# A change to a kernel

A Trainium2 kernel in Tile. Each change is traced through the code before it is run; then its result is given, and at the end why.

## The inputs

From the reference program:

~~~python
D_MODEL = 1024
BATCH = 1
SEQ = 1024
DEPTH = 1
DEC_BATCH = 8
DEC_SEQ = 8
PAST_LEN = 8192
PAGE_SIZE = 128
SGU_WIDTH = D_MODEL
SGU_GROUPS = 4
SGU_CHUNK = 128
MLSTM_WIDTH = D_MODEL
MLSTM_HEADS = 4
MLSTM_DK = MLSTM_WIDTH // MLSTM_HEADS
MLSTM_DV = MLSTM_WIDTH // MLSTM_HEADS
MLSTM_CHUNK = 128
POOL_WIDTH = D_MODEL
POOL_WINDOWS = (2, 4, 8, 16)
POOL_GROUPS = 4
POOL_BUF = 15
N_BRANCH = 3
EPS = 1e-6
IN_SIZES = (N_BRANCH * D_MODEL, SGU_WIDTH, SGU_WIDTH, SGU_WIDTH,
            MLSTM_WIDTH, MLSTM_WIDTH, MLSTM_WIDTH, MLSTM_WIDTH, MLSTM_WIDTH,
            MLSTM_HEADS, MLSTM_HEADS, POOL_WIDTH, POOL_WIDTH)
N_IN = sum(IN_SIZES)
kernel_name = "gated_sgu_mlstm_pool_decoder_step"
_first_inputs = setup_inputs
_narrow_inputs = setup_inputs
~~~

The reference program's inputs, by name, type and shape:

~~~text
x_prompt: float32 [1, 1024, 1024]
x_sample: float32 [8, 8, 1024]
c_prompt: float32 [1, 1024]
c_sample: float32 [8, 1024]
state_mlstm_C: float32 [1, 8, 4, 256, 256]
state_mlstm_n: float32 [1, 8, 4, 256]
state_mlstm_m: float32 [1, 8, 4]
state_pool: float32 [1, 8, 15, 1024]
w_mod: float32 [1, 1024, 3072]
b_mod: float32 [1, 3072]
norm_g: float32 [1, 1024]
w_in: float32 [1, 1024, 13320]
b_if: float32 [1, 8]
sgu_ln_g: float32 [1, 1024]
sgu_ln_b: float32 [1, 1024]
w_sgu: float32 [1, 4, 128, 128]
b_sgu: float32 [1, 4, 128]
mlstm_norm_g: float32 [1, 1024]
w_pool: float32 [1, 4, 256, 256]
pool_scale: float32 [1, 1024]
w_br_a: float32 [1, 1024, 1024]
w_br_b: float32 [1, 1024, 1024]
w_br_c: float32 [1, 1024, 1024]
w_out: float32 [1, 1024, 1024]
final_norm_g: float32 [1024]
~~~

## The kernel

This version passes the check below. Parts that the changes do not touch are left out, as marked.

~~~python
import numpy as np
import concourse.bacc as bacc
import concourse.bass as bass
import concourse.tile as tile
from concourse import mybir
from concourse.bass_utils import run_bass_kernel_spmd
F32 = mybir.dt.float32
F32R = mybir.dt.float32r
AF = mybir.ActivationFunctionType
ALU = mybir.AluOpType
PSUM = bass.MemoryType.PSUM
DRAM = bass.MemoryType.DRAM
D = 1024
TP = 1024
NB = 8
TS = 64
T = TP + TS
NH = 4
KT = 8
EPS = 1e-6
NEG = -1e30
GROUPS = ((0, 364), (364, 362), (726, 362))
WINDOWS = (2, 4, 8, 16)
PB = 15
SW = 1088
QK = 2
NQ = KT // QK
PW = 264
class Stream:
    def __init__(self, kb):
        self.kb = kb
        self.queue = []
        self.loads = []
        self.nload = 0
        self.nprep = 0
        self.ahead = 4
    def add(self, src, cols=256):
        p = dict(src=src, cols=cols, hi=None, lo=None, done=0)
        self.queue.append(p)
        for q in range(NQ):
            self.loads.append([p, q, None])
        return p
    def load(self):
        if self.nload >= len(self.loads):
            return
        ent = self.loads[self.nload]
        p, q, _ = ent
        t = self.kb.wraw.tile([128, QK, PW], F32, tag="raw", name=f"raw{self.nload}")
        self.kb.nc.sync.dma_start(t[:, :, : p["cols"]], p["src"][:, q * QK : (q + 1) * QK, :])
        ent[2] = t
        self.nload += 1
    def step(self):
        if self.nprep >= len(self.loads):
            return
        while self.nload < min(self.nprep + self.ahead, len(self.loads)):
            self.load()
        p, q, t = self.loads[self.nprep]
        kb = self.kb
        n = p["cols"]
        if p["hi"] is None:
            p["hi"] = kb.wsp.tile([128, KT, PW], F32R, tag="whi", name=f"whi{self.nprep}")
            p["lo"] = kb.wsp.tile([128, KT, PW], F32R, tag="wlo", name=f"wlo{self.nprep}")
        sl = slice(q * QK, (q + 1) * QK)
        hi = p["hi"][:, sl, :n]
        kb.A.copy(hi, t[:, :, :n])
        kb.V.tensor_tensor(out=p["lo"][:, sl, :n], in0=t[:, :, :n], in1=hi.bitcast(F32), op=ALU.subtract)
        p["done"] += 1
        self.loads[self.nprep][2] = None
        self.nprep += 1
        while self.nload < min(self.nprep + self.ahead, len(self.loads)):
            self.load()
    def need(self, p):
        while p["done"] < NQ:
            self.step()
    def ahead_of(self, p):
        i = self.queue.index(p) + 1
        return i < len(self.queue) and self.queue[i]["done"] < NQ
class Builder:
    def __init__(self, tc, ins, outs):
        self.tc = tc
        self.nc = tc.nc
        self.i = ins
        self.o = outs
        self.V = tc.nc.vector
        self.A = tc.nc.scalar
        self.G = tc.nc.gpsimd
        self.PE = tc.nc.tensor
        self.S = tc.nc.sync
        self.side = []
        self.uid = 0
    def nm(self, s):
        self.uid += 1
        return f"{s}_{self.uid}"
    def slot(self, shape, dt=F32, name="s"):
        n = int(np.prod(shape[1:]))
        assert n <= SW, shape
        t = self.slots.tile([128, SW], dt, tag="s", name=self.nm(name))
        v = t[: shape[0], :n]
        if len(shape) == 3:
            v = v.rearrange("p (a b) -> p a b", b=shape[2])
        elif len(shape) == 4:
            v = v.rearrange("p (a b c) -> p a b c", b=shape[2], c=shape[3])
        return v
    def ps(self):
        return self.psum.tile([128, 512], F32, tag="ps", name=self.nm("ps"))
    def const(self, shape, name, dt=F32):
        return self.consts.tile(shape, dt, name=name)
    def cload(self, key, shape=None, src=None):
        src = self.i[key] if src is None else src
        t = self.const(list(shape or src.shape), "c_" + key)
        self.S.dma_start(t, src)
        return t
    def split(self, src, hi, lo):
        self.A.copy(hi, src)
        self.V.tensor_tensor(out=lo, in0=src, in1=hi.bitcast(F32), op=ALU.subtract)
    def rsqrt(self, y, x, t):
        self.rsqrt_start(y, x)
        self.rsqrt_end(y, x, t)
    def rsqrt_start(self, y, x):
        p, n = x.shape
        self.G.tensor_tensor(out=y, in0=x, in1=self.mhalf[:p, :n], op=ALU.pow)
    def rsqrt_end(self, y, x, t):
        self.V.scalar_tensor_tensor(out=t, in0=y, scalar=-0.5, in1=x, op0=ALU.mult, op1=ALU.mult)
        self.V.tensor_tensor(out=t, in0=t, in1=y, op=ALU.mult)
        self.V.scalar_tensor_tensor(out=y, in0=t, scalar=1.5, in1=y, op0=ALU.add, op1=ALU.mult)
    def tick(self, n=1):
        for _ in range(n):
            while self.side:
                try:
                    next(self.side[0])
                    break
                except StopIteration:
                    self.side.pop(0)
            else:
                return
    def drain(self):
        while self.side:
            self.tick()
    def prep_some(self, panel, u, total):
        want = -(-NQ * (u + 2) // max(1, total - 1))
        nxt = self.st.queue.index(panel) + 1
        if nxt < len(self.st.queue):
            p = self.st.queue[nxt]
            while p["done"] < min(NQ, want):
                self.st.step()
    def b_panel(self, panel, acts, evac, nk=KT, kouter=False, hook=None):
        self.st.need(panel)
        hi, lo = panel["hi"], panel["lo"]
        units = [(f, g) for f in range(2) for g in range(3)]
        def mms(ps, f, g, k):
            g0, n = GROUPS[g]
            ah, al = acts[k]
            fs = slice(f * 128, f * 128 + 128)
            trip = ((hi, ah), (hi, al), (lo, ah))
            for j, (w, a) in enumerate(trip):
                self.PE.matmul(ps[:, :n], w[:, k, fs], a[:, g0 : g0 + n],
                               start=(k == 0 and j == 0), stop=(k == nk - 1 and j == 2))
        if kouter:
            pss = [self.ps() for _ in units]
            for k in range(nk):
                if hook is not None:
                    hook(k)
                for (f, g), p in zip(units, pss):
                    mms(p, f, g, k)
                self.prep_some(panel, k, nk)
            for (f, g), p in zip(units, pss):
                evac(f, g, p[:, : GROUPS[g][1]])
            return
        for u, (f, g) in enumerate(units):
            p = self.ps()
            for k in range(nk):
                mms(p, f, g, k)
            evac(f, g, p[:, : GROUPS[g][1]])
            self.prep_some(panel, u, len(units))
            self.tick()
    def a_panel(self, panel, acts, stack, evac, cols=256):
        self.st.need(panel)
        hi, lo = panel["hi"], panel["lo"]
        for t in range(9):
            p = self.ps()
            if t < 8:
                ts = slice(t * 128, t * 128 + 128)
                for k in range(KT):
                    ah, al = acts[k]
                    for j, (a, w) in enumerate(((ah, hi), (ah, lo), (al, hi))):
                        self.PE.matmul(p[:, :cols], a[:, ts], w[:, k, :cols],
                                       start=(k == 0 and j == 0), stop=(k == KT - 1 and j == 2))
                evac(t, p[:, :cols])
            else:
                for k in range(KT):
                    for j, w in enumerate((hi, lo)):
                        self.PE.matmul(p[:, :cols], stack[:, k, :], w[:, k, :cols],
                                       start=(k == 0 and j == 0), stop=(k == KT - 1 and j == 1))
                r = self.tmp.tile([64, PW], F32, tag="smp", name=self.nm("smp"), bufs=2)
                self.A.copy(r[:, :cols], p[64:128, :cols])
                self.V.tensor_tensor(out=r[:, :cols], in0=r[:, :cols], in1=p[0:64, :cols], op=ALU.add)
                evac(t, r[:, :cols])
            self.prep_some(panel, t, 9)
            self.tick()
    def build(self):
        tc = self.tc
        with (
            tc.tile_pool(name="consts", bufs=1) as self.consts,
            tc.tile_pool(name="wraw", bufs=5) as self.wraw,
            tc.tile_pool(name="wsp", bufs=2) as self.wsp,
            tc.tile_pool(name="tmp", bufs=3) as self.tmp,
            tc.tile_pool(name="slots", bufs=33) as self.slots,
            tc.tile_pool(name="psum", bufs=8, space=PSUM) as self.psum,
            tc.tile_pool(name="dram", bufs=1, space=DRAM) as self.dram,
        ):
            with tc.manual_schedule():
                self.body()
    def dtile(self, shape, name):
        return self.dram.tile(shape, F32, name=name)
    def body(self):
        i = self.i
        self.st = st = Stream(self)
        pan = {}
        order = (["q"], ["va"], ["k"], ["v"], ["zb"], ["ob"])
        for (nm_,) in order:
            for n in range(4):
                g = nm_ == "zb" and n == 0
                src = i["w_zb0"] if g else i["w_in"][self.PANEL[nm_] + n]
                pan[nm_, n] = st.add(src, 264 if g else 256)
        for n in range(4):
            for nm_ in ("p", "zc"):
                pan[nm_, n] = st.add(i["w_in"][self.PANEL[nm_] + n])
        for n in range(4):
            for nm_ in ("u", "za"):
                pan[nm_, n] = st.add(i["w_in"][self.PANEL[nm_] + n])
        for n in range(12):
            pan["mg", n] = st.add(i["w_in"][self.PANEL["mg"] + n])
        for x in (2, 0, 1):
            for n in range(4):
                pan["br", x, n] = st.add(i["w_br"][x * 4 + n])
        for n in range(4):
            pan["out", n] = st.add(i["w_out"][n])
        self.pan = pan
        self.qd = self.dtile([8, 128, T], "qd")
        self.kd = self.dtile([8, 128, T], "kd")
        self.vd = self.dtile([T, D], "vd")
        self.od = self.dtile([T, D], "od")
        self.zd = self.dtile([T, D], "zd")
        self.sd = [self.dtile([128, T], f"sd{f}") for f in range(8)]
        self.yd = {x: [self.dtile([128, T], f"yd{x}_{f}") for f in range(8)] for x in (0, 2)}
        self.ybd = self.dtile([8, 128, T], "ybd")
        self.mgd = [self.dtile([128, T], f"mgd{f}") for f in range(24)]
        self.rowd = self.dtile([2, NH, T], "rowd")
        self.decd = self.dtile([NH, 16], "decd")
        self.gated = self.dtile([9, D], "gated")
        self.start()
        self.inputs_of_mixers()
        self.pool_branch()
        self.merge_gates()
        self.finish()
    def start(self):
        i, V, A, G, PE, S = self.i, self.V, self.A, self.G, self.PE, self.S
        cT = self.cload("cT")
        raws, xs = {}, []
        def ssload(k):
            if k < KT:
                raws[k] = [self.slot([128, 4, 256], name="ss") for _ in range(2)]
                for j in range(2):
                    S.dma_start(raws[k][j], i["w_ms"][k, j])
        def xload():
            k = len(xs)
            x = self.slot([128, T], name="x")
            S.dma_start(x, i["xT"][k])
            xs.append(x)
        ssload(0)
        sel = self.cload("sel")
        bmod = self.cload("bmodT")
        ng = self.cload("norm_gT")
        nss = 1
        for what in self.ORDER_DMA:
            if what == "m":
                ssload(nss)
                nss += 1
            elif what == "x":
                xload()
            else:
                self.st.load()
        self.ident = self.cload("ident")
        zero = self.zero = self.const([128, 64], "zero")
        G.memset(zero, 0.0)
        self.mhalf = self.const([128, 16], "mhalf")
        G.memset(self.mhalf, -0.5)
        ones = self.const([128, 1], "ones")
        G.memset(ones, 1.0)
        self.scs = self.slot([128, KT, 64], F32R, name="scs")
        V.tensor_copy(self.scs, zero.unsqueeze(1).to_broadcast([128, KT, 64]))
        sc = self.const([128, KT, 9], "sc")
        A.activation(sc, cT, AF.Tanh, scale=0.5)
        V.scalar_tensor_tensor(out=sc, in0=sc, scalar=1.0, in1=cT, op0=ALU.add, op1=ALU.mult)
        V.tensor_scalar(sc, sc, 0.5, None, ALU.mult)
        A.copy(self.scs[:, :, 0:9], sc)
        V.tensor_tensor(out=self.scs[:, :, 32:41], in0=sc, in1=self.scs[:, :, 0:9].bitcast(F32), op=ALU.subtract)
        am = self.const([128, KT, 9], "am")
        sm = self.const([128, KT, 9], "sm")
        xsp, xas = [], {}
        sqs = []
        smp = slice(TP, T)
        bview = lambda ap: ap.rearrange("p (b j) -> p b j", j=8)
        bcol = lambda ap: ap.unsqueeze(2).to_broadcast([128, 8, 8])
        wsp, pmod = {}, {}
        def split_mod(k):
            wsp[k] = []
            for j in range(2):
                hi = self.slot([128, 4, 256], F32R, name="ssh")
                lo = self.slot([128, 4, 256], F32R, name="ssl")
                self.split(raws[k][j], hi, lo)
                wsp[k].append((hi, lo))
            raws.pop(k)
        def mul_mod(k):
            p = pmod[k] = self.ps()
            w = wsp.pop(k)
            for kk in range(KT):
                for j in range(2):
                    PE.matmul(p[:64, :256], self.scs[:, kk, :], w[kk // 4][j][:, kk % 4, :],
                              start=(kk == 0 and j == 0), stop=(kk == KT - 1 and j == 1))
        def copy_mod(k):
            t = self.tmp.tile([64, PW], F32, tag="smp", name=self.nm("smp"), bufs=2)
            A.copy(t[:, :256], pmod[k][:64, :256])
            pmod[k] = t
        def turn_mod(k):
            t = pmod.pop(k)
            p = self.ps()
            for j in range(2):
                PE.matmul(p[:, j * 16 : j * 16 + 9], t[:, j * 128 : j * 128 + 128], sel, start=True, stop=True)
            V.tensor_scalar(sm[:, k, :], p[:, 0:9], bmod[:, 0, k : k + 1], None, ALU.add)
            V.tensor_scalar(am[:, k, :], p[:, 16:25], bmod[:, 1, k : k + 1], ng[:, k : k + 1], ALU.add, ALU.mult)
        def scale_x(k):
            x = xs[k]
            xa = xas[k] = self.slot([128, T], name="xa")
            V.tensor_scalar(xa[:, :TP], x[:, :TP], am[:, k, 0:1], None, ALU.mult)
            V.tensor_tensor(out=bview(xa[:, smp]), in0=bview(x[:, smp]), in1=bcol(am[:, k, 1:9]), op=ALU.mult)
            hi = self.slot([128, T], F32R, name="xhi")
            lo = self.slot([128, T], F32R, name="xlo")
            xsp.append((hi, lo))
            A.copy(hi, xa)
        def low_x(k):
            V.tensor_tensor(out=xsp[k][1], in0=xas[k], in1=xsp[k][0].bitcast(F32), op=ALU.subtract)
        def square(k):
            x = xs[k]
            xs[k] = None
            sq = self.slot([128, T], name="sq") if k else None
            if k == 0:
                sqs.append(self.slot([128, T], name="acc"))
                A.activation(sqs[0], x, AF.Square)
            else:
                A.activation(sq, x, AF.Square)
                G.tensor_tensor(out=sqs[0], in0=sqs[0], in1=sq, op=ALU.add)
        rs = self.const([128, 9], "rs")
        rb = self.slot([128, T], name="rb")
        def rms_sum():
            p = self.ps()
            for t in range(9):
                m = 128 if t < 8 else 64
                PE.matmul(p[:m, t : t + 1], sqs[0][:, t * 128 : t * 128 + m], ones, start=True, stop=True)
            ms = self.const([128, 9], "ms")
            rt = self.const([128, 9], "rt")
            V.memset(ms, 1.0)
            V.tensor_scalar(ms[:, :8], p[:, :8], 1.0 / D, EPS, ALU.mult, ALU.add)
            V.tensor_scalar(ms[:64, 8:9], p[:64, 8:9], 1.0 / D, EPS, ALU.mult, ALU.add)
            self.rsqrt(rs, ms, rt)
        def rms_rows():
            for b in range(3):
                p = self.ps()
                n = 0
                for t in range(4 * b, min(9, 4 * b + 4)):
                    m = 128 if t < 8 else 64
                    PE.matmul(p[:, n : n + m], rs[:m, t : t + 1].to_broadcast([m, 128]), self.ident[:m, :m],
                              start=True, stop=True)
                    n += m
                A.copy(rb[:, b * 512 : b * 512 + n], p[:, :n])
        def mms(w, sums, k):
            ah, al = xsp[k]
            for part in (0, 1):
                for u in range(6):
                    f, (g0, n) = u // 3, GROUPS[u % 3]
                    fs = slice(f * 128, f * 128 + 128)
                    for j, (ww, a) in enumerate(((1, al),) if part else ((1, ah), (0, ah))):
                        PE.matmul(sums[u][:, :n], w["hi" if ww else "lo"][:, k, fs], a[:, g0 : g0 + n],
                                  start=(k == 0 and part == 0 and j == 0), stop=(k == KT - 1 and part == 1))
        self.h = []
        self.hs = self.slot([128, KT, 128], F32R, name="hstack")
        def h_scale(k):
            if k < KT:
                x = xas[k]
                (V, G)[k % 2].tensor_tensor(out=x, in0=x, in1=rb, op=ALU.mult)
        def make_h(k):
            if k >= KT:
                return
            x = xas.pop(k)
            V.tensor_tensor(out=bview(x[:, smp]), in0=bview(x[:, smp]), in1=bcol(sm[:, k, 1:9]), op=ALU.add)
            hh = self.slot([128, T], F32R, name="hhi")
            hl = self.slot([128, T], F32R, name="hlo")
            A.activation(hh[:, :TP], x[:, :TP], AF.Identity, bias=sm[:, k, 0:1])
            A.copy(hh[:, smp], x[:, smp])
            h_scale(k + 2)
            V.scalar_tensor_tensor(out=hl[:, :TP], in0=x[:, :TP], scalar=sm[:, k, 0:1], in1=hh[:, :TP].bitcast(F32),
                                   op0=ALU.add, op1=ALU.subtract)
            V.tensor_tensor(out=hl[:, smp], in0=x[:, smp], in1=hh[:, smp].bitcast(F32), op=ALU.subtract)
            G.tensor_copy(self.hs[:, k, 0:64], hh[:, smp].bitcast(F32))
            G.tensor_copy(self.hs[:, k, 64:128], hl[:, smp].bitcast(F32))
            self.h.append((hh, hl))
        def shift_mm(w):
            p = self.ps()
            for k in range(KT):
                for j in ("hi", "lo"):
                    PE.matmul(p[:64, :256], self.scs2[:, k, :], w[j][:, k, :256],
                              start=(k == 0 and j == "hi"), stop=(k == KT - 1 and j == "lo"))
            t = self.tmp.tile([64, PW], F32, tag="smp", name=self.nm("smp"), bufs=2)
            A.copy(t[:, :256], p[:64, :256])
            return t
        def shift_turn(t):
            p = self.ps()
            for j in range(2):
                PE.matmul(p[:, j * 16 : j * 16 + 9], t[:, j * 128 : j * 128 + 128], sel, start=True, stop=True)
            sw = self.tmp.tile([128, 2, 9], F32, tag="sw", name=self.nm("sw"), bufs=2)
            V.tensor_copy(sw, p[:, 0:32].rearrange("p (f x) -> p f x", x=16)[:, :, 0:9])
            return sw
        def raw_rows(sums):
            rows = [self.slot([128, T], name="row") for _ in range(2)]
            for u in range(6):
                f, (g0, n) = u // 3, GROUPS[u % 3]
                if u % 2:
                    V.tensor_copy(rows[f][:, g0 : g0 + n], sums[u][:, :n])
                else:
                    A.copy(rows[f][:, g0 : g0 + n], sums[u][:, :n])
            return rows
        def finish_rows(n, rows, sw, f):
            r = rows[f]
            G.tensor_tensor(out=r, in0=r, in1=rb, op=ALU.mult)
            A.activation(r[:, :TP], r[:, :TP], AF.Identity, bias=sw[:, f, 0:1])
            V.tensor_tensor(out=bview(r[:, smp]), in0=bview(r[:, smp]), in1=bcol(sw[:, f, 1:9]), op=ALU.add)
            G.dma_start(self.qd[2 * n + f], r)
        w0, w1 = self.pan["q", 0], self.pan["q", 1]
        sums = [self.ps() for _ in range(6)]
        seq = self.ORDER_PE
        nxt = {"m": 0, "x": 0}
        todo = list(seq)
        ready = []
        def prepare():
            if not todo:
                return
            what = todo.pop(0)
            k = nxt[what]
            nxt[what] += 1
            if what == "m":
                split_mod(k)
            else:
                scale_x(k)
            ready.append((what, k))
        prepare()
        prepare()
        V.tensor_scalar(bmod[:, 1, :], bmod[:, 1, :], 1.0, None, ALU.add)
        turned = 0
        while ready:
            what, k = ready.pop(0)
            if what == "m":
                mul_mod(k)
                copy_mod(k)
                if k:
                    turn_mod(k - 1)
                    turned = k
                prepare()
            else:
                low_x(k)
                if turned == KT - 1:
                    turn_mod(KT - 1)
                    turned = KT
                prepare()
                square(k)
                self.st.step()
                mms(w0, sums, k)
        self.scs2 = self.slot([128, KT, 64], F32R, name="scs2")
        V.tensor_copy(self.scs2, zero.unsqueeze(1).to_broadcast([128, KT, 64]))
        A.copy(self.scs2[:, :, 0:9], sm)
        V.tensor_tensor(out=self.scs2[:, :, 32:41], in0=sm, in1=self.scs2[:, :, 0:9].bitcast(F32), op=ALU.subtract)
        rows = raw_rows(sums)
        sums = [self.ps() for _ in range(6)]
        sw = []
        for k in range(KT):
            mms(w1, sums, k)
            if k == 1:
                t = shift_mm(w0)
            if k == 2:
                sw.append(shift_turn(t))
                rms_sum()
            if k == 3:
                rms_rows()
            if k > 3:
                self.st.step()
        t = shift_mm(w1)
        sw.append(shift_turn(t))
        for f in range(2):
            finish_rows(0, rows, sw[0], f)
        rows = raw_rows(sums)
        for f in range(2):
            finish_rows(1, rows, sw[1], f)
        h_scale(0)
        h_scale(1)
        for k in range(KT):
            xsp[k] = None
            make_h(k)
        self.side = [self.gen_gate()]
        self.b_panel(self.pan["q", 2], self.h, self.evac_rows(2, self.qd))
    def evac_rows(self, n, dst, scale=None):
        st = {}
        def evac(f, g, ps):
            g0, w = GROUPS[g]
            if g == 0:
                st[f] = self.slot([128, T], name="row")
            if scale is None:
                self.A.copy(st[f][:, g0 : g0 + w], ps)
            else:
                self.A.mul(st[f][:, g0 : g0 + w], ps, scale)
            if g == 2:
                self.G.dma_start(dst[2 * n + f], st.pop(f))
        return evac
    def gen_gate(self):
        i, V, S, PE = self.i, self.V, self.S, self.PE
        row = self.slot([9, D], name="gate")
        bm = self.slot([9, D], name="bgate")
        S.dma_start(bm, i["bmodg"].partition_broadcast(9))
        def load(n):
            if n == 4:
                return None
            w = []
            for j in range(2):
                raw = self.slot([128, 4, 256], name="wg")
                S.dma_start(raw, i["w_mg"][n][:, j * 4 : j * 4 + 4, :])
                w.append([raw, None, None])
            return w
        nxt = load(0)
        yield
        for n in range(4):
            w = nxt
            for j in range(2):
                w[j][1:] = [self.slot([128, 4, 256], F32R, name="wgs") for _ in range(2)]
                self.split(*w[j])
            nxt = load(n + 1)
            yield
            p = self.ps()
            for k in range(KT):
                for j in (1, 2):
                    PE.matmul(p[:64, :256], self.scs[:, k, :], w[k // 4][j][:, k % 4, :],
                              start=(k == 0 and j == 1), stop=(k == KT - 1 and j == 2))
            r = row[:, n * 256 : n * 256 + 256]
            self.A.copy(r, p[32:41, :256])
            V.tensor_tensor(out=r, in0=r, in1=p[0:9, :256], op=ALU.add)
            V.tensor_tensor(out=r, in0=r, in1=bm[:, n * 256 : n * 256 + 256], op=ALU.add)
            yield
        V.tensor_scalar(row, row, 0.5, None, ALU.mult)
        self.G.dma_start(self.gated, row)
        yield
    def inputs_of_mixers(self):
        i, V, A, G, S = self.i, self.V, self.A, self.G, self.S
        sg = self.slot([128, 2, NH, 128], name="sgc")
        self.w_sguT, self.bsgu = sg[:, 0], sg[:, 1]
        S.dma_start(self.w_sguT, i["w_sguT"])
        self.w_sguS = self.cload("w_sguS")
        cm = self.slot([128, 128], name="keep")
        S.dma_start(cm, i["keep"])
        cms = self.slot([64, 64], name="keepS")
        S.dma_start(cms, i["keepS"])
        S.dma_start(self.bsgu, i["b_sgu"].partition_broadcast(128))
        self.maskp = self.cload("maskp")
        self.masks = self.cload("masks")
        self.bmask = self.cload("bmask")
        self.bif = self.cload("b_ifT")
        self.sm0 = self.cload("state_mT")
        self.n0 = self.cload("state_nT")
        self.ngc = self.cload("mnorm_gT")
        self.psc = self.cload("pool_scaleT")
        self.invc = self.const([128, NH, 16], "invc")
        S.dma_start(self.invc, i["invcnt"].partition_broadcast(128))
        for n in range(3, 4):
            self.b_panel(self.pan["q", n], self.h, self.evac_rows(n, self.qd))
        for g in range(NH):
            V.tensor_tensor(out=self.w_sguT[:, g, :], in0=self.w_sguT[:, g, :], in1=cm, op=ALU.mult)
            V.tensor_tensor(out=self.w_sguS[:, g, :], in0=self.w_sguS[:, g, :], in1=cms, op=ALU.mult)
        V.tensor_scalar(self.bsgu, self.bsgu, 0.5, None, ALU.mult)
        V.tensor_scalar(self.ngc, self.ngc, 0.5, None, ALU.mult)
        V.tensor_scalar(self.psc, self.psc, 0.5, None, ALU.mult)
        self.drain()
        self.scs = None
        self.va = [self.slot([128, D], name="va") for _ in range(9)]
        for n in range(4):
            def evac(t, src, n=n):
                m = src.shape[0]
                A.activation(self.va[t][:m, n * 256 : n * 256 + 256], src, AF.Gelu_apprx_tanh)
            self.a_panel(self.pan["va", n], self.h, self.hs, evac)
        self.drain()
        self.side = [self.gen_ln(), self.gen_sgu()]
        for n in range(4):
            self.b_panel(self.pan["k", n], self.h, self.evac_rows(n, self.kd, 0.0625))
        for n in range(4):
            self.a_panel(self.pan["v", n], self.h, self.hs, self.evac_tok(n, self.vd, "copy"))
        self.drain()
        self.gsb = self.const([128, 9, 8], "gsb")
        for n in range(4):
            if n == 1:
                self.side = [self.gen_gates()]
            self.a_panel(self.pan["zb", n], self.h, self.hs, self.evac_tok(n, self.zd, "silu"),
                         cols=264 if n == 0 else 256)
        for n in range(4):
            self.a_panel(self.pan["ob", n], self.h, self.hs, self.evac_tok(n, self.od, "tanh"))
        self.drain()
    def evac_tok(self, n, dst, kind):
        V, A = self.V, self.A
        st = {}
        def evac(t, src):
            m = src.shape[0]
            if t % 4 == 0:
                st[0] = self.slot([128, 4, 256], name="tok")
            out = st[0][:m, t % 4, :]
            v = src[:, :256]
            if kind == "copy":
                if m == 64:
                    V.tensor_copy(out, v)
                else:
                    A.copy(out, v)
            elif kind == "tanh":
                A.activation(out, v, AF.Tanh, scale=0.5)
            else:
                th = self.tmp.tile([128, 364], F32, tag="tt", name=self.nm("th"), bufs=4)
                A.activation(th[:m, :256], v, AF.Tanh, scale=0.5)
                V.scalar_tensor_tensor(out=out, in0=th[:m, :256], scalar=1.0, in1=v, op0=ALU.add, op1=ALU.mult)
                if src.shape[1] > 256:
                    A.copy(self.gsb[:m, t, :], src[:, 256:264])
            cs = slice(n * 256, n * 256 + 256)
            if t == 8:
                self.G.dma_start(dst[TP:T, cs], out)
            elif t % 4 == 3:
                r0 = (t - 3) * 128
                self.G.dma_start(dst[r0 : r0 + 512, cs].rearrange("(c p) f -> p c f", p=128), st[0])
        return evac
    def gen_ln(self):
        i, V, G, S = self.i, self.V, self.G, self.S
        lg = self.slot([128, D], name="lng")
        lb = self.slot([128, D], name="lnb")
        S.dma_start(lg, i["sgu_ln_g"].partition_broadcast(128))
        S.dma_start(lb, i["sgu_ln_b"].partition_broadcast(128))
        mv = self.const([128, 9, 2], "ln_mv")
        var = self.const([128, 9], "ln_var")
        rs = self.const([128, 9], "ln_rs")
        rt = self.const([128, 9], "ln_rt")
        V.memset(mv, 1.0)
        for t in range(9):
            m = 128 if t < 8 else 64
            b6 = self.tmp.tile([128, 2, 6], F32, tag="b6", name=self.nm("b6"))
            for j in range(2):
                V.bn_stats(b6[:m, j, :], self.va[t][:m, j * 512 : j * 512 + 512])
            V.bn_aggr(mv[:m, t, :], b6[:m])
            yield
        V.tensor_scalar(var, mv[:, :, 1], EPS, None, ALU.add)
        self.rsqrt(rs, var, rt)
        yield
        for t in range(9):
            m = 128 if t < 8 else 64
            a = self.va[t][:m]
            V.tensor_scalar(a, a, mv[:m, t, 0:1], rs[:m, t : t + 1], ALU.subtract, ALU.mult)
            V.tensor_tensor(out=a, in0=a, in1=lg[:m], op=ALU.mult)
            V.tensor_tensor(out=a, in0=a, in1=lb[:m], op=ALU.add)
            if t == 8:
                G.dma_start(self.o["sgu"], a)
            yield
    def gen_sgu(self):
        V, G, PE = self.V, self.G, self.PE
        for f in range(8):
            g = f // 2
            fs = slice(f * 128, f * 128 + 128)
            s = self.slot([128, T], name="s")
            for b in range(3):
                p = self.ps()
                if b < 2:
                    for j in range(4):
                        PE.matmul(p[:, j * 128 : j * 128 + 128], self.va[b * 4 + j][:, fs], self.w_sguT[:, g, :],
                                  start=True, stop=True)
                    V.scalar_tensor_tensor(
                        out=s[:, b * 512 : b * 512 + 512].rearrange("p (c t) -> p c t", t=128),
                        in0=p.rearrange("p (c t) -> p c t", t=128), scalar=0.5,
                        in1=self.bsgu[:, g, :].unsqueeze(1).to_broadcast([128, 4, 128]), op0=ALU.mult, op1=ALU.add)
                else:
                    PE.matmul(p[:, :64], self.va[8][:64, fs], self.w_sguS[:, g, :], start=True, stop=True)
                    V.scalar_tensor_tensor(
                        out=s[:, TP:T].rearrange("p (c t) -> p c t", t=8),
                        in0=p[:, :64].rearrange("p (c t) -> p c t", t=8), scalar=0.5,
                        in1=self.bsgu[:, g, 0:8].unsqueeze(1).to_broadcast([128, 8, 8]), op0=ALU.mult, op1=ALU.add)
                    G.dma_start(self.sd[f], s)
                yield
        self.va = self.w_sguT = self.bsgu = None
    def gen_gates(self):
        i, V, A, G, PE, S = self.i, self.V, self.A, self.G, self.PE, self.S
        row = lambda nm_: self.slot([NH, T], name=nm_)
        kp, ng = row("kp"), row("ngr")
        S.dma_start(kp, i["rst"])
        S.dma_start(ng, i["rstneg"])
        ir, fr = row("ir"), row("fr")
# ... lines 702 to 738 left out
        def view(r, p):
            o, c, l, j = p
            return r[:, o : o + c * l].rearrange("p (c l) -> p c l", l=l)
        def col(r, p):
            o, c, l, j = p
            return r[:, j : j + c].unsqueeze(2).to_broadcast([NH, c, l])
# ... lines 745 to 791 left out
    def pool_branch(self):
# ... lines 793 to 795 left out
        for g in range(4):
# ... lines 797 to 802 left out
            def evac_p(f, gr, ps, g=g, pbs=pbs, pss=pss):
                g0, n = GROUPS[gr]
                if gr == 0:
                    pbs[f] = self.slot([128, 16 + TP], name="pb")
                    pss[f] = self.tmp.tile([128, 8, 23], F32, tag="psb", name=self.nm("psb"), bufs=2)
                    sp = self.tmp.tile([128, 8, PB], F32, tag="spl", name=self.nm("spl"), bufs=2)
# ... lines 809 to 817 left out
            def gen_pool(g=g, w=w, pbs=pbs, pss=pss, gates=gates, wsl=wsl):
                pooled = {}
                for f in range(2):
# ... lines 821 to 823 left out
                    sbufs = [self.tmp.tile([128, 8, 23], F32, tag="psa", name=self.nm("psa"), bufs=2) for _ in bufs]
# ... lines 825 to 868 left out
                if g == 3:
                    G.dma_start(self.o["pool_p"], npp)
                    G.dma_start(self.o["pool_s"], nps)
            self.side.append(gen_pool())
            def evac_z(f, gr, ps, g=g, gates=gates):
                g0, n = GROUPS[gr]
                if gr == 0:
                    gates[f] = self.slot([128, T], name="zc")
                z = gates[f][:, g0 : g0 + n]
                A.activation(z, ps, AF.Tanh, scale=0.5)
                V.scalar_tensor_tensor(out=z, in0=z, scalar=1.0, in1=ps, op0=ALU.add, op1=ALU.mult)
            self.b_panel(self.pan["zc", g], self.h, evac_z)
    def merge_gates(self):
        V, A, G, S = self.V, self.A, self.G, self.S
        self.side += [self.gen_prompt(), self.gen_sample()]
        for n in range(4):
# ... lines 885 to 887 left out
            def evac_u(f, g, ps):
                g0, w = GROUPS[g]
                t = self.tmp.tile([128, 364], F32, tag="tt", name=self.nm("ev"), bufs=4)
                A.activation(t[:, :w], ps, AF.Gelu_apprx_tanh)
                s = ss[f][:, g0 : g0 + w]
                V.tensor_tensor(out=s, in0=s, in1=t[:, :w], op=ALU.mult)
            def evac_za(f, g, ps, n=n):
                g0, w = GROUPS[g]
                t = self.tmp.tile([128, 364], F32, tag="tt", name=self.nm("ev"), bufs=4)
                A.activation(t[:, :w], ps, AF.Tanh, scale=0.5)
                V.scalar_tensor_tensor(out=t[:, :w], in0=t[:, :w], scalar=1.0, in1=ps, op0=ALU.add, op1=ALU.mult)
                s = ss[f][:, g0 : g0 + w]
                V.tensor_tensor(out=s, in0=s, in1=t[:, :w], op=ALU.mult)
                if g == 2:
                    G.dma_start(self.yd[0][2 * n + f], s0[f])
# ... lines 903 to 905 left out
        for n in range(12):
            st = {}
            def evac(f, g, ps, n=n):
                g0, w = GROUPS[g]
                if g == 0:
                    st[f] = self.slot([128, T], name="mg")
                A.activation(st[f][:, g0 : g0 + w], ps, AF.Tanh, scale=0.5)
                if g == 2:
                    G.dma_start(self.mgd[2 * n + f], st.pop(f))
            if n < 11:
                self.b_panel(self.pan["mg", n], self.h, evac)
# ... lines 917 to 920 left out
    def prep_y(self, x):
        self.acts = getattr(self, "acts", {})
        self.acts[x] = []
        for _ in range(3):
            self.prep_tile(x)
    def prep_tile(self, x):
        k = len(self.acts[x])
        if k >= KT:
            return
        raw = self.slot([128, T], name="yraw")
        self.S.dma_start(raw, self.ybd[k] if x == 1 else self.yd[x][k])
        hi = self.slot([128, T], F32R, name="yhi")
        lo = self.slot([128, T], F32R, name="ylo")
        self.split(raw, hi, lo)
        self.acts[x].append((hi, lo))
    def free_and_prep(self, cur, x):
        def hook(k):
            if k > 1:
                self.prep_tile(x)
        return hook
    def lstm_tail(self, c, m, t1, st6, den, zb):
        V, G = self.V, self.G
        sm = self.tmp.tile([128, 8, NH], F32, tag="lsm", name=self.nm("lsm"), bufs=2)
        mv = self.tmp.tile([128, NH, 2], F32, tag="lmv", name=self.nm("lmv"), bufs=2)
# ... lines 945 to 959 left out
    def lstm_out(self, m, t1, t0):
        V, G, PE = self.V, self.G, self.PE
# ... lines 962 to 972 left out
    def weights_rows(self, c, m, t0, mask):
        rb = self.slot([128, 2, NH, m], name="rb")
        for j in range(2):
            self.S.dma_start(rb[:, j], self.rowd[j, :, t0 : t0 + m].partition_broadcast(128))
        return rb
    def gen_prompt(self):
        V, A, G, PE, S = self.V, self.A, self.G, self.PE, self.S
        C = [self.slot([128, NH, 258], name="C") for _ in range(2)]
        def loads(c):
            t0 = c * 128
            q = self.slot([128, 8, 128], name="qc")
            k = self.slot([128, 8, 128], name="kc")
            S.dma_start(q, self.qd[:, :, t0 : t0 + 128].rearrange("f p t -> p f t"))
            S.dma_start(k, self.kd[:, :, t0 : t0 + 128].rearrange("f p t -> p f t"))
            return q, k, self.weights_rows(c, 128, t0, self.maskp)
        def late(c):
            t0 = c * 128
            v = self.slot([128, NH, 258], name="v")
            S.dma_start(v[:, :, 0:256], self.vd[t0 : t0 + 128].rearrange("t (h e) -> t h e", e=256))
            G.memset(v[:, :, 256:257], 1.0)
            o = self.slot([128, NH, 256], name="o")
            S.dma_start(o, self.od[t0 : t0 + 128].rearrange("t (h e) -> t h e", e=256))
            return v, o
        nxt = loads(0)
        yield
        for c in range(8):
# ... lines 999 to 1008 left out
            E = self.slot([128, 2, NH, 128], name="E")
# ... lines 1010 to 1029 left out
            st6 = self.tmp.tile([128, NH, 6], F32, tag="st6", name=self.nm("st6"), bufs=2)
            den = self.tmp.tile([128, NH], F32, tag="den", name=self.nm("den"), bufs=2)
# ... lines 1032 to 1069 left out
    def gen_sample(self):
# ... lines 1071 to 1082 left out
        E = self.slot([64, 2, NH, m], name="E")
# ... lines 1084 to 1130 left out
        st6 = self.tmp.tile([128, NH, 6], F32, tag="st6", name=self.nm("st6"), bufs=2)
        den = self.tmp.tile([128, NH], F32, tag="den", name=self.nm("den"), bufs=2)
# ... lines 1133 to 1138 left out
        def load(n):
            if n >= 16:
                return
            h, b2 = divmod(n, 4)
            Ct = pair[n] = self.slot([128, 2, 2, 258], name="C0")
            for b in range(2):
                S.dma_start(Ct[:, b, :, 0:256], i["state_C"][2 * b2 + b, h].rearrange("(d p) e -> p d e", p=128))
            G.tensor_copy(Ct[:, :, :, 256], self.n0[:, h, 2 * b2 : 2 * b2 + 2, :])
            G.memset(Ct[:, :, :, 257:258], 0.0)
        def head(h):
            if h >= NH:
                return
            for d in range(2):
                z = qz[d].rearrange("p (b x) -> p b x", x=136)
                for j in range(2):
                    V.tensor_copy(z[:, :, j * 64 : j * 64 + 8],
                                  qh[:, j, 2 * h + d, :].bitcast(F32).rearrange("p (b t) -> p b t", t=8))
            km = kms[h] = [self.slot([96, 4, 256], F32R, name="km") for _ in range(2)]
            for b in range(8):
                V.tensor_scalar(km[b // 4][:, b % 4, :], kst[b // 4][:, h, :].bitcast(F32), self.bmask[:, b % 4 : b % 4 + 1], None, ALU.mult)
        def parts(x):
            if x >= 32:
                return
            Cs = spl[x] = self.slot([128, 2, 2, 258], F32R, name="Cs")
            self.split(pair[x // 2][:, x % 2], Cs[:, 0], Cs[:, 1])
        def finish_head(h):
            pn = pns.pop(h)
            r = t1[:, h, :]
            V.tensor_tensor(out=r, in0=r, in1=pn[0:64, :258], op=ALU.add)
            u = self.tmp.tile([64, PW], F32, tag="smp", name=self.nm("smp"), bufs=2)
            A.copy(u[:, :258], pn[64:128, :258])
            V.tensor_tensor(out=r, in0=r, in1=u[:, :258], op=ALU.add)
            A.activation(den[:m, h : h + 1], t1[:, h, 256:257], AF.Abs, scale=2.0)
# ... lines 1172 to 1177 left out
        for x in range(32):
# ... lines 1179 to 1187 left out
            for d in range(2):
                p = self.ps()
                PE.matmul(p[:, :258], kms[h][bb // 4][:, bb % 4, d * 128 : d * 128 + 128], vst[bb // 4][:, h, :],
                          start=True, stop=True)
                pu.append(p)
            parts(x + 1)
            for d in range(2):
# ... lines 1195 to 1219 left out
    def finish(self):
# ... lines 1221 to 1225 left out
        for xi, x in enumerate((2, 0, 1)):
            if x == 1:
                self.drain()
            for n in range(4):
                mg = {}
                def evac(f, g, ps, x=x, xi=xi, n=n):
                    g0, w = GROUPS[g]
                    ft = 2 * n + f
                    if f not in mg:
                        mg[f] = self.slot([128, T], name="mgr")
                        S.dma_start(mg[f], self.mgd[x * 8 + ft])
# ... lines 1237 to 1253 left out
                else:
# ... lines 1255 to 1258 left out
                    self.b_panel(self.pan["br", x, n], acts, evac, kouter=True, hook=self.free_and_prep(acts, y))
                    while len(self.acts[y]) < KT:
                        self.prep_tile(y)
                    self.acts[x] = None
# ... lines 1263 to 1276 left out
        for t in range(9):
            m = 128 if t < 8 else 64
            r = self.slot([128, D], name="xo")
            S.dma_start(r[:m], i["x_tok"][t * 128 : t * 128 + m])
            xo.append(r)
        ssq = self.const([128, 9, 4], "ssq")
        fin = self.const([128, 9, 4], "fin")
        def final(t, stage):
            m = 128 if t < 8 else 64
            s, v, y, w = (fin[:m, t, j : j + 1] for j in range(4))
            if stage == 0:
                V.tensor_reduce(s, ssq[:m, t, :], mybir.AxisListType.X, ALU.add)
                V.tensor_scalar(v, s, 1.0 / D, EPS, ALU.mult, ALU.add)
                self.rsqrt_start(y, v)
            elif stage == 1:
                self.rsqrt_end(y, v, w)
            else:
                V.scalar_tensor_tensor(out=xo[t][:m], in0=xo[t][:m], scalar=y, in1=fg[:m], op0=ALU.mult, op1=ALU.mult)
                S.dma_start(self.o["y"][t * 128 : t * 128 + m], xo[t][:m])
        for n in range(4):
            cs = slice(n * 256, n * 256 + 256)
            def evac(t, src, n=n, cs=cs):
                m = src.shape[0]
                gt = gp if t < 8 else gs
                tt = self.tmp.tile([128, 364], F32, tag="tt", name=self.nm("tt"), bufs=4)
                V.tensor_tensor(out=tt[:m, :256], in0=gt[:m, cs], in1=src, op=ALU.mult)
                V.tensor_tensor(out=xo[t][:m, cs], in0=xo[t][:m, cs], in1=tt[:m, :256], op=ALU.add)
                t2 = self.tmp.tile([128, 364], F32, tag="tt", name=self.nm("tt"), bufs=4)
                A.activation(t2[:m, :256], xo[t][:m, cs], AF.Square, accum_out=ssq[:m, t, n : n + 1])
                if n == 3:
                    for stage in (2, 1, 0):
                        if 0 <= t - stage:
                            final(t - stage, stage)
# ... lines 1310 to 1313 left out
_BLOCKS = (("mg", 0, 12), ("u", 3072, 4), ("va", 4096, 4), ("za", 5120, 4), ("q", 6144, 4), ("k", 7168, 4),
           ("v", 8192, 4), ("ob", 9216, 4), ("zb", 10240, 4), ("p", 11272, 4), ("zc", 12296, 4))
_PANEL = {}
# ... lines 1317 to 1323 left out
def _layout(x):
    a = {k: np.asarray(v) for k, v in x.items()}
    f = np.float32
    L = {}
# ... lines 1328 to 1338 left out
    def panels(w):
        n = w.shape[1] // 256
        return w.reshape(8, 128, n, 256).transpose(2, 1, 0, 3)
# ... lines 1342 to 1388 left out
_OUTS = {"y": (T, D), "C_p": (NH, 256, 256), "n_p": (128, NH, 2), "m_p": (NH, 1), "pool_p": (128, 8, PB),
         "C_s": (NB, NH, 256, 256), "n_s": (128, NH, 8, 2), "m_s": (NH, 8), "pool_s": (128, 8, 8, PB),
         "sgu": (TS, D)}
def kernel(**inputs):
    L = _layout(inputs)
    nc = bacc.Bacc("TRN2", target_bir_lowering=False, num_devices=1)
    arrays, ins, outs = {}, {}, {}
    for k, v in L.items():
        arrays[f"in_{k}_dram"] = v
        ins[k] = nc.dram_tensor(f"in_{k}_dram", v.shape, mybir.dt.from_np(v.dtype), kind="ExternalInput").ap()
    for n, (k, s) in enumerate(_OUTS.items()):
        outs[k] = nc.dram_tensor(f"out_{n}_dram", s, F32, kind="ExternalOutput").ap()
# ... lines 1401 to 1418 left out
~~~

## The check

Each version is built for the chip and then run in the instruction-level simulator with its race detector on. The run must end, and the outputs must be finite and agree with the reference within bounds. A version can fail by a data race, a semaphore race, a deadlock, NaN or inf, wrong values, a read of memory that it has not written, or a refusal by the build. The simulator fills memory that was never written with NaN and refuses most reads of bytes that still belong to an earlier tile. Tile gives a tile its slot at its first write; tiles of one tag take their slots in the order in which the code first writes them, while other ready work may be reordered; a deadlock over slots is found when the kernel is built.

## Change 1, to the kernel above

~~~diff
--- before.py
+++ after.py
@@ -49,7 +49,7 @@
         self.kb.nc.sync.dma_start(t[:, :, : p["cols"]], p["src"][:, q * QK : (q + 1) * QK, :])
         ent[2] = t
         self.nload += 1
-    def step(self):
+    def step(self, between=None):
         if self.nprep >= len(self.loads):
             return
         while self.nload < min(self.nprep + self.ahead, len(self.loads)):
@@ -63,6 +63,8 @@
         sl = slice(q * QK, (q + 1) * QK)
         hi = p["hi"][:, sl, :n]
         kb.A.copy(hi, t[:, :, :n])
+        if between is not None:
+            between()
         kb.V.tensor_tensor(out=p["lo"][:, sl, :n], in0=t[:, :, :n], in1=hi.bitcast(F32), op=ALU.subtract)
         p["done"] += 1
         self.loads[self.nprep][2] = None
@@ -456,6 +458,12 @@
         prepare()
         V.tensor_scalar(bmod[:, 1, :], bmod[:, 1, :], 1.0, None, ALU.add)
         turned = 0
+        lows = []
+        def low():
+            k = len(lows)
+            if k < len(xsp):
+                low_x(k)
+                lows.append(k)
         while ready:
             what, k = ready.pop(0)
             if what == "m":
@@ -465,15 +473,20 @@
                     turn_mod(k - 1)
                     turned = k
                 prepare()
+                if k == KT - 2:
+                    self.st.step()
             else:
-                low_x(k)
+                if k == 0:
+                    low()
                 if turned == KT - 1:
                     turn_mod(KT - 1)
                     turned = KT
-                prepare()
+                if k < KT - 1:
+                    self.st.step(prepare)
+                low()
                 square(k)
-                self.st.step()
                 mms(w0, sums, k)
+        self.st.step()
         self.scs2 = self.slot([128, KT, 64], F32R, name="scs2")
         V.tensor_copy(self.scs2, zero.unsqueeze(1).to_broadcast([128, KT, 64]))
         A.copy(self.scs2[:, :, 0:9], sm)
@@ -481,8 +494,10 @@
         rows = raw_rows(sums)
         sums = [self.ps() for _ in range(6)]
         sw = []
+        nh = 0
         for k in range(KT):
             mms(w1, sums, k)
+            xsp[k] = None
             if k == 1:
                 t = shift_mm(w0)
             if k == 2:
@@ -490,20 +505,20 @@
                 rms_sum()
             if k == 3:
                 rms_rows()
+                h_scale(0)
+                h_scale(1)
             if k > 3:
                 self.st.step()
+                make_h(nh)
+                make_h(nh + 1)
+                nh += 2
         t = shift_mm(w1)
+        rows2 = raw_rows(sums)
         sw.append(shift_turn(t))
         for f in range(2):
             finish_rows(0, rows, sw[0], f)
-        rows = raw_rows(sums)
         for f in range(2):
-            finish_rows(1, rows, sw[1], f)
-        h_scale(0)
-        h_scale(1)
-        for k in range(KT):
-            xsp[k] = None
-            make_h(k)
+            finish_rows(1, rows2, sw[1], f)
         self.side = [self.gen_gate()]
         self.b_panel(self.pan["q", 2], self.h, self.evac_rows(2, self.qd))
     def evac_rows(self, n, dst, scale=None):
~~~

### Trace

1. The diff, hunk by hunk.
- `step(self, between=None)` and `between()`: a callback runs between the ACT copy into `whi` and the DVE subtract into `wlo`. It touches tags `raw`, `whi` and `wlo`.
- `lows`/`low()`: a counter that issues `low_x` in order, guarded by `len(xsp)`.
- m branch: a `self.st.step()` when `k == KT - 2`.
- x branch: `low_x(k)` becomes `low()`. `prepare()` moves into `self.st.step(prepare)` under `k < KT - 1`, and the old unconditional step goes.
- After the loop: one new `self.st.step()`, ahead of `scs2`.
- Second loop: `xsp[k] = None` moves in; `h_scale(0)` and `h_scale(1)` run at k = 3; `make_h` runs two per trip for k = 4..7.
- Tail: `rows2` is taken before `shift_turn`, and the old `h_scale`/`make_h` block goes.

2. Is each `lo` of x written before `mms(w0, sums, k)` reads it? `low()` issues `low_x(len(lows))` when `len(lows) < len(xsp)`. At x0 the first call gives low 0 and the second gives low 1 if `scale_x(1)` has run. At x3 the call gives 4, or 3 if the list had lagged. At x7 `len(xsp)` is 8 and low 7 is done either here or at x6. Every trip k calls `low()` before `mms`, and `xsp` holds entry k because k was taken from `ready`. Hence `low_x(k)` always precedes its reader.

3. Does moving `prepare` break the order of `am`? `scale_x(k)` reads `am[:, k, ...]`, written by `turn_mod(k)`. `turn_mod(KT - 1)` still stands above `self.st.step(prepare)`, and the m branch keeps `turn_mod(k - 1)` before its own `prepare()`. `ORDER_PE` is not printed, but the relative order of turns and prepares is unchanged. Skipping `prepare` at x7 loses nothing if x7 is the last item; `mms` with `stop` at k = 7 and the following reads of all of `sm` fit that.

4. Are the "s" slots enough (33)? At x5 in the first loop: `xs` 5..7 make 3, `xa` 8, `xhi` 8, `xlo` 7, plus `scs`, `acc`, `sq`: 29. In the second loop at k = 4: `scs`, `scs2`, `rb`, 2 rows, 8 `xas`, 6 remaining `xsp`, `hs` and 4 new h tiles give 24. At k = 7 after both `make_h`: 16 h tiles, `hs`, `scs`, `scs2`, `rb`, 2 rows: 22, then 2 for `rows2`. All stay below 33.

5. `make_h` data. `rb` is written by `rms_rows()` at k = 3, immediately before `h_scale(0)`. Inside `make_h(k)`, `h_scale(k + 2)` scales the tiles for the next trips; `nh` goes 0, 2, 4, 6, so k = 0..7 each appear once and `self.h` stays in order. `xas[k]` is scaled in place only after `low_x(k)` has read it. `sm` is complete since `turn_mod(7)`.

6. PSUM (8 tiles). The second loop holds 6 `sums`; `shift_mm` and `shift_turn` add up to two, and the `rms` tiles follow. `raw_rows(sums)` now precedes `shift_turn` at the tail, which only releases banks sooner. The `smp` tile `t` of `shift_mm(w1)` is read by the later `shift_turn(t)`, with 2 buffers. No pressure is added here.

7. Count the steps, since `whi` and `wlo` come from `wsp` with `bufs=2` and `NQ = KT // QK` = 4 quarters make one panel.
Before the change: one step per x trip, 8 in all. Loads 0..3 are q0 (`w0`) and 4..7 are q1 (`w1`). The second loop then steps at k = 4..7, loads 8..11, which are q2. Its first `whi` write stood after `shift_mm(w0)` at k = 1, the last reader of `w0`.
After the change: m6 steps once (load 0). x0..x6 step seven times (loads 1..7 if m6 came first, the same total otherwise). That is already 8, so `w0` and `w1` are complete. The new `self.st.step()` after the loop is the ninth: load 8, panel ("q", 2), quarter 0.

8. Does the ninth step fall away through a guard? `if self.nprep >= len(self.loads): return` sees 8 against a list of four entries for each of several dozen panels, so it goes on. The m branch meets `k == 6` exactly once: `turned` has to reach KT - 1, which only m7 sets, and `turn_mod(KT - 1)` needs `pmod[7]`. So nine steps are certain.

9. What does load 8 need? `p["hi"] is None`, so a third `whi` and a third `wlo` are made, and `kb.A.copy(hi, t[:, :, :n])` is the first write of that `whi`. The two slots belong to `w0` and `w1`. A slot is released only after every accessor of its tile. For `w0` that includes `shift_mm(w0)`, issued at k = 1 of the second loop. For `w1` it includes all of `mms(w1, sums, k)` and `shift_mm(w1)`. Neither has been issued yet.

10. Can `shift_mm(w0)` get ahead of the blocked copy? It reads `self.scs2`, whose columns are written by `A.copy(self.scs2[:, :, 0:9], sm)`, on ACT behind the blocked copy. The Trainium skill's page on PSUM states that the ScalarE queue is strict FIFO. So the `scs2` copy waits for the q2 copy, which waits for `w0`'s release, which waits for `shift_mm(w0)`, which waits for `scs2`. `raw_rows(sums)` also puts ACT copies behind it, and the new `sums` need those banks. The cycle closes.
Could the builder reorder the ACT copies out of it? The body runs under `tc.manual_schedule()`, which points to the written order being kept. If other ready ACT work could overtake a copy waiting for a slot, the cycle would open. That is the one doubt left.

11. A second place of the same kind: the second loop's four steps are now loads 9..12. Loads 9..11 finish q2 at k = 6; load 12 at k = 7 begins q3 and asks for another `whi` while `w1` still has `shift_mm(w1)` after the loop. On the engines alone PE could still reach that read, but a strictly ordered slot allocation finds no free slot there either.

12. Weighing. Low parts, h tiles, PSUM and the "s" slots all close. The step count does not: 1 + 7 + 1 = 9 steps run before the last reader of `w0`, where two `wsp` buffers allow 8. Races and stale reads are unlikely to come first, since the slot wait precedes any reuse of bytes. The forecast is a deadlock over the `whi` slots, found when the kernel is built.

Verdict before the run: it deadlocks (chance of passing: 14 in 100).

### Result

The version deadlocked.

~~~text
DeadlockException: Deadlock detected!
Tile raw13_917 (needed by I-918, InstDMACopy from kernel.py::49) is waiting for a slot of tag 'raw' of pool 'wraw' (bufs=5); all of that tag's slots are held by raw10_670, raw11_696, raw12_745, raw8_606, raw9_638.
Tile whi8_741 (needed by I-743, InstTensorCopy from kernel.py::65) is waiting for a slot of tag 'whi' of pool 'wsp' (bufs=2); all of that tag's slots are held by whi0_459, whi4_596.
Tile ps_127_761 (needed by I-769, InstMatmult from kernel.py::385) is waiting for a slot of tag 'ps' of pool 'psum' (bufs=8); all of that tag's slots are held by ps_125_759, ps_126_760, ps_28_219, ps_29_220, ps_30_221, ps_31_222, ps_32_223, ps_33_224.
If the tiles on a line above must be live at the same time, raise bufs= for their tag or give some of them another tag.
  line 1416, in kernel: with tile.TileContext(nc) as tc:
~~~

## Trying a fix

Steps 7 to 10 found this fault: `whi8_741` is the ninth step's first write, held off by `whi0_459` (`w0`) and `whi4_596` (`w1`). `raw13_917` and `ps_127_761` wait behind it. Deleting the extra step also removes step 11's load 12; merely moving it would keep that.

~~~diff
--- before.py
+++ after.py
@@ -487,5 +487,4 @@
                 square(k)
                 mms(w0, sums, k)
-        self.st.step()
         self.scs2 = self.slot([128, KT, 64], F32R, name="scs2")
         V.tensor_copy(self.scs2, zero.unsqueeze(1).to_broadcast([128, KT, 64]))
~~~

Eight steps, one at m6 and seven at x0 to x6, complete `w0` and `w1`. Loads 8 to 11 then come at k = 4 to 7, after `shift_mm(w0)` at k = 1, and load 12 waits until `b_panel`. No tile is added. The remaining risk is a fault of the earlier `make_h` calls or of the "s" slots that this deadlock hid; the counts leave room, so passing is likely. Chance of passing: 90 in 100.

The patched version passed the check.

The run confirms that eight steps before the second loop suffice and that its early `make_h` calls fit; it was not run on a chip. The patch cures the fault and gives up the early start of q2. "merely moving it would keep that" holds only for a move to a place before `shift_mm(w1)`: placed after `shift_mm(w1)`, the extra step would take load 12 when the last printed reader of `w1` is already written, a placement not run.

## Why change 1 failed

Tile frees a slot only after every access to its tile, so a third panel may begin only where the work that ends the first one's use does not itself wait behind that fill. Before the change, eight steps filled two panels, and the next came at k = 4, after `shift_mm(w0)` at k = 1. That placement kept the `scs2` writes and the `raw_rows` copies, on both ACT and DVE, ahead of the third panel's first write.

On a chip. The build stops while the instructions are being ordered, so no program exists and nothing reaches a chip.

The trace in hindsight. Steps 7 to 10 decided it, with the right nine steps against eight.

Step 6 is false in "No pressure is added here": the added step keeps the six old sums held, and with two new ones all eight banks are full. Step 10 half corrects this but names only ACT; `raw_rows` copies the odd-numbered sums on DVE. Step 10 is also false in that the cycle "would open" if ready ACT work could overtake the blocked copy: the ACT write of `scs2` must follow `V.tensor_copy(self.scs2, ...)`, which stands on DVE behind load 8's subtract, and that subtract needs the blocked copy.

Step 11 is false in "finds no free slot there either": `w1`'s slot is freed by `shift_mm(w1)` on PE, which needs nothing from load 12, and the message shows engines advancing separately. That case was not run; the patched version takes no load 12 in that loop.

Step 10 took `manual_schedule` as a sign that the written order is kept, and the result bears this out. Step 3 rested on the unprinted `ORDER_PE`.

To carry over. When a change moves or adds a prefetch step in a manually ordered kernel, count the buffers begun by the steps issued before the last reader of the oldest buffer (here three, at `NQ` = 4 steps each) against `bufs`. Then check whether the engines blocked by the extra fill also carry work, here the `scs2` writes and PSUM copies, which that reader needs.
